# Expert-ranking pipeline of the tail stage: ordering between successive heads when the picked indices are reduced and combined on the vector engine

A Trainium2 kernel in raw Bass, reviewed for correctness before it was run.

## The reference

~~~python
import jax, jax.numpy as jnp
from jax import lax
import numpy as np
D_MODEL = 1024
BATCH = 1
SEQ = 1024
DEPTH = 1
DEC_BATCH = 8
DEC_SEQ = 4
PAST_LEN = 1024
PAGE_SIZE = 128
N_META = 16
CONV_WIDTH = 512
CONV_K = 3
N_HEADS = 8
QK_NOPE = 64
QK_ROPE = 32
QK_HEAD = QK_NOPE + QK_ROPE
V_HEAD = 64
Q_LORA = 384
KV_LORA = 256
ROPE_THETA = 10000.0
ATTN_SCALE = QK_HEAD ** -0.5
NEG_INF = -1e30
Q_BLOCK = 128
PEER_HEADS = 8
PEER_NKEYS = 128
PEER_EXPERTS = PEER_NKEYS * PEER_NKEYS
PEER_QDIM = 256
PEER_HALF = PEER_QDIM // 2
PEER_TOPK = 16
PEER_BLOCK = 256
EPS = 1e-6
IN_WIDTHS = (CONV_WIDTH, CONV_WIDTH, CONV_WIDTH, Q_LORA, KV_LORA, QK_ROPE, D_MODEL, D_MODEL)
IN_TOTAL = sum(IN_WIDTHS)
IN_OFFSETS = np.cumsum(IN_WIDTHS)[:-1].tolist()
kernel_name = 'mla_shortconv_peer_hybrid'
def rmsnorm(x, g):
    xf = x.astype(jnp.float32)
    y = xf * lax.rsqrt(jnp.mean(jnp.square(xf), axis=-1, keepdims=True) + EPS)
    return (y * g.astype(jnp.float32)).astype(x.dtype)
def rope_tables(pos):
    inv_freq = ROPE_THETA ** (-jnp.arange(0, QK_ROPE, 2, dtype=jnp.float32) / QK_ROPE)
    ang = pos.astype(jnp.float32)[:, None] * inv_freq[None, :]
    return jnp.cos(ang), jnp.sin(ang)
def apply_rope(x, cos, sin):
    xf = x.astype(jnp.float32)
    x1, x2 = xf[..., :QK_ROPE // 2], xf[..., QK_ROPE // 2:]
    return jnp.concatenate([x1 * cos - x2 * sin, x2 * cos + x1 * sin], axis=-1).astype(x.dtype)
def in_projection(h, w_in):
    return jnp.split(h @ w_in, IN_OFFSETS, axis=-1)
def short_conv(u_ext, conv_w, n_out):
    return sum(conv_w[k] * u_ext[:, k:k + n_out] for k in range(CONV_K))
def mla_queries(q_lat, cos, sin, g_q_lat, w_uq, g_q_nope, g_q_rope):
    cq = rmsnorm(q_lat, g_q_lat)
    q = jnp.einsum('blc,chd->blhd', cq, w_uq)
    qn = rmsnorm(q[..., :QK_NOPE], g_q_nope)
    qr = apply_rope(rmsnorm(q[..., QK_NOPE:], g_q_rope), cos[:, None, :], sin[:, None, :])
    return qn, qr
def mla_latent(kv_lat, kr_raw, cos, sin, g_kv_lat, g_k_rope):
    return rmsnorm(kv_lat, g_kv_lat), apply_rope(rmsnorm(kr_raw, g_k_rope), cos, sin)
def mla_keys(ckv, w_uk, g_k_nope):
    return rmsnorm(jnp.einsum('...kc,chd->...khd', ckv, w_uk), g_k_nope)
def attend(qn, qr, q_pos, kn, kr, ckv, k_pos, w_uv):
    s = (jnp.einsum('bqhd,bkhd->bhqk', qn, kn, preferred_element_type=jnp.float32)
         + jnp.einsum('bqhd,bkd->bhqk', qr, kr, preferred_element_type=jnp.float32))
    s = jnp.where(k_pos[None, :] <= q_pos[:, None], s * ATTN_SCALE, NEG_INF)
    p = jax.nn.softmax(s, axis=-1).astype(ckv.dtype)
    o_lat = jnp.einsum('bhqk,bkc->bqhc', p, ckv)
    return jnp.einsum('bqhc,chd->bqhd', o_lat, w_uv)
def prompt_attention(qn, qr, kn, kr, ckv, w_uv, with_meta):
    b, n_tot = kn.shape[:2]
    n_real = n_tot - N_META
    nb = n_real // Q_BLOCK
    pos = jnp.arange(n_tot)
    def blocks(a):
        a = a[:, a.shape[1] - n_real:]
        return jnp.moveaxis(a.reshape(b, nb, Q_BLOCK, *a.shape[2:]), 1, 0)
    def one_block(args):
        bqn, bqr, bpos = args
        return attend(bqn, bqr, bpos, kn, kr, ckv, pos, w_uv)
    out = lax.map(one_block, (blocks(qn), blocks(qr), pos[N_META:].reshape(nb, Q_BLOCK)))
    out = jnp.moveaxis(out, 0, 1).reshape(b, n_real, N_HEADS, V_HEAD)
    if with_meta:
        mp = pos[:N_META]
        meta = attend(qn[:, :N_META], qr[:, :N_META], mp, kn[:, :N_META], kr[:, :N_META], ckv[:, :N_META], mp, w_uv)
        out = jnp.concatenate([meta, out], axis=1)
    return out
def sample_attention(qn, qr, ckv_new, kr_new, pool_ckv, pool_kr, page_table, w_uk, w_uv, g_k_nope):
    dec_seq = qn.shape[1]
    q_pos = PAST_LEN + jnp.arange(dec_seq)
    k_pos = jnp.arange(PAST_LEN + dec_seq)
    def one_seq(args):
        pages, sqn, sqr, sckv, skr = args
        ckv_all = jnp.concatenate([pool_ckv[pages].reshape(-1, KV_LORA), sckv], axis=0)
        kr_all = jnp.concatenate([pool_kr[pages].reshape(-1, QK_ROPE), skr], axis=0)
        kn = mla_keys(ckv_all, w_uk, g_k_nope)
        return attend(sqn[None], sqr[None], q_pos, kn[None], kr_all[None], ckv_all[None], k_pos, w_uv)[0]
    return lax.map(one_seq, (page_table, qn, qr, ckv_new, kr_new))
def branch_merge(b_gate, conv_y, attn_heads, gate_c, gate_a, w_conv_out, w_attn_out, w_mix_out):
    conv_o = (b_gate * conv_y) @ w_conv_out
    attn_o = attn_heads.reshape(*attn_heads.shape[:-2], N_HEADS * V_HEAD) @ w_attn_out
    return (jax.nn.sigmoid(gate_c) * conv_o + jax.nn.sigmoid(gate_a) * attn_o) @ w_mix_out
def peer_block(h, w_peer_q, sub_keys, expert_u, expert_v):
    t = h.shape[0]
    q = (h @ w_peer_q).reshape(t, PEER_HEADS, 2, PEER_HALF)
    s = jnp.einsum('thcd,chnd->thcn', q, sub_keys, preferred_element_type=jnp.float32)
    s1, i1 = lax.top_k(s[:, :, 0], PEER_TOPK)
    s2, i2 = lax.top_k(s[:, :, 1], PEER_TOPK)
    cand = (s1[..., :, None] + s2[..., None, :]).reshape(t, PEER_HEADS, PEER_TOPK * PEER_TOPK)
    cidx = (i1[..., :, None] * PEER_NKEYS + i2[..., None, :]).reshape(t, PEER_HEADS, PEER_TOPK * PEER_TOPK)
    best, sel = lax.top_k(cand, PEER_TOPK)
    eidx = jnp.take_along_axis(cidx, sel, axis=-1)
    g = jax.nn.softmax(best, axis=-1).astype(h.dtype)
    a = jax.nn.gelu(jnp.einsum('thkd,td->thk', expert_u[eidx], h), approximate=False)
    return jnp.einsum('thk,thkd->td', g * a, expert_v[eidx])
def peer(h, w_peer_q, sub_keys, expert_u, expert_v):
    b, l, d = h.shape
    n = b * l
    nb = -(-n // PEER_BLOCK)
    flat = jnp.pad(h.reshape(n, d), ((0, nb * PEER_BLOCK - n), (0, 0))).reshape(nb, PEER_BLOCK, d)
    out = lax.map(lambda hb: peer_block(hb, w_peer_q, sub_keys, expert_u, expert_v), flat)
    return out.reshape(nb * PEER_BLOCK, d)[:n].reshape(b, l, d)
def setup_inputs(seed: int = 0) -> dict:
    key = jax.random.key(seed)
    ks = iter(jax.random.split(key, 40))
    nrm = lambda shape, scale: jax.random.normal(next(ks), shape, jnp.float32) * scale
    gain = lambda shape: 1.0 + 0.02 * jax.random.normal(next(ks), shape, jnp.float32)
    n_pages = PAST_LEN // PAGE_SIZE
    n_used = DEC_BATCH * n_pages
    n_phys = n_used + max(1, n_used // 4)
    page_table = jax.random.permutation(next(ks), n_phys)[:n_used].reshape(DEC_BATCH, n_pages).astype(jnp.int32)
    return {
        'x_prompt': nrm((BATCH, SEQ, D_MODEL), 1.0),
        'x_sample': nrm((DEC_BATCH, DEC_SEQ, D_MODEL), 1.0),
        'cache_ckv': nrm((DEPTH, n_phys, PAGE_SIZE, KV_LORA), 1.0),
        'cache_krope': nrm((DEPTH, n_phys, PAGE_SIZE, QK_ROPE), 1.0),
        'state_conv': nrm((DEPTH, DEC_BATCH, CONV_K - 1, CONV_WIDTH), 1.0),
        'page_table': page_table,
        'meta_tokens': nrm((N_META, D_MODEL), 1.0),
        'norm_mix': gain((DEPTH, D_MODEL)),
        'w_in': nrm((DEPTH, D_MODEL, IN_TOTAL), D_MODEL ** -0.5),
        'conv_w': nrm((DEPTH, CONV_K, CONV_WIDTH), CONV_K ** -0.5),
        'w_conv_out': nrm((DEPTH, CONV_WIDTH, D_MODEL), CONV_WIDTH ** -0.5),
        'g_q_lat': gain((DEPTH, Q_LORA)),
        'w_uq': nrm((DEPTH, Q_LORA, N_HEADS, QK_HEAD), Q_LORA ** -0.5),
        'g_q_nope': gain((DEPTH, QK_NOPE)),
        'g_q_rope': gain((DEPTH, QK_ROPE)),
        'g_kv_lat': gain((DEPTH, KV_LORA)),
        'g_k_rope': gain((DEPTH, QK_ROPE)),
        'w_uk': nrm((DEPTH, KV_LORA, N_HEADS, QK_NOPE), KV_LORA ** -0.5),
        'w_uv': nrm((DEPTH, KV_LORA, N_HEADS, V_HEAD), KV_LORA ** -0.5),
        'g_k_nope': gain((DEPTH, QK_NOPE)),
        'w_attn_out': nrm((DEPTH, N_HEADS * V_HEAD, D_MODEL), (N_HEADS * V_HEAD) ** -0.5),
        'w_mix_out': nrm((DEPTH, D_MODEL, D_MODEL), D_MODEL ** -0.5),
        'norm_ffn': gain((DEPTH, D_MODEL)),
        'w_peer_q': nrm((DEPTH, D_MODEL, PEER_HEADS * PEER_QDIM), D_MODEL ** -0.5),
        'peer_sub_keys': nrm((DEPTH, 2, PEER_HEADS, PEER_NKEYS, PEER_HALF), PEER_HALF ** -0.5),
        'peer_u': nrm((DEPTH, PEER_EXPERTS, D_MODEL), D_MODEL ** -0.5),
        'peer_v': nrm((DEPTH, PEER_EXPERTS, D_MODEL), PEER_HEADS ** -0.5),
    }
def reference(x_prompt, x_sample, cache_ckv, cache_krope, state_conv, page_table, meta_tokens, norm_mix, w_in,
              conv_w, w_conv_out, g_q_lat, w_uq, g_q_nope, g_q_rope, g_kv_lat, g_k_rope, w_uk, w_uv, g_k_nope,
              w_attn_out, w_mix_out, norm_ffn, w_peer_q, peer_sub_keys, peer_u, peer_v):
    n_batch, n_real, _ = x_prompt.shape
    n_tot = N_META + n_real
    dec_seq = x_sample.shape[1]
    cos_p, sin_p = rope_tables(jnp.arange(n_tot))
    cos_s, sin_s = rope_tables(PAST_LEN + jnp.arange(dec_seq))
    meta = jnp.broadcast_to(meta_tokens[None].astype(x_prompt.dtype), (n_batch, N_META, D_MODEL))
    xp = jnp.concatenate([meta, x_prompt], axis=1)
    xs = x_sample
    ckv_p, kr_p, conv_p, ckv_s, kr_s, conv_s = [], [], [], [], [], []
    for layer in range(DEPTH):
        r0 = N_META if layer == DEPTH - 1 else 0
        hp = rmsnorm(xp, norm_mix[layer])
        b_g, c_g, x_in, q_lat, kv_lat, kr_raw, gate_c, gate_a = in_projection(hp, w_in[layer])
        u = c_g * x_in
        u_ext = jnp.pad(u, ((0, 0), (CONV_K - 1, 0), (0, 0)))[:, r0:]
        conv_y = short_conv(u_ext, conv_w[layer], n_tot - r0)
        ckv, kr = mla_latent(kv_lat, kr_raw, cos_p, sin_p, g_kv_lat[layer], g_k_rope[layer])
        qn, qr = mla_queries(q_lat[:, r0:], cos_p[r0:], sin_p[r0:], g_q_lat[layer], w_uq[layer],
                             g_q_nope[layer], g_q_rope[layer])
        kn = mla_keys(ckv, w_uk[layer], g_k_nope[layer])
        attn = prompt_attention(qn, qr, kn, kr, ckv, w_uv[layer], r0 == 0)
        mix = branch_merge(b_g[:, r0:], conv_y, attn, gate_c[:, r0:], gate_a[:, r0:],
                           w_conv_out[layer], w_attn_out[layer], w_mix_out[layer])
        xp = xp[:, r0:] + mix
        xp = xp + peer(rmsnorm(xp, norm_ffn[layer]), w_peer_q[layer], peer_sub_keys[layer], peer_u[layer], peer_v[layer])
        ckv_p.append(ckv)
        kr_p.append(kr)
        conv_p.append(u[:, n_tot - (CONV_K - 1):])
        hs = rmsnorm(xs, norm_mix[layer])
        b_g, c_g, x_in, q_lat, kv_lat, kr_raw, gate_c, gate_a = in_projection(hs, w_in[layer])
        u_ext = jnp.concatenate([state_conv[layer], c_g * x_in], axis=1)
        conv_y = short_conv(u_ext, conv_w[layer], dec_seq)
        ckv, kr = mla_latent(kv_lat, kr_raw, cos_s, sin_s, g_kv_lat[layer], g_k_rope[layer])
        qn, qr = mla_queries(q_lat, cos_s, sin_s, g_q_lat[layer], w_uq[layer], g_q_nope[layer], g_q_rope[layer])
        attn = sample_attention(qn, qr, ckv, kr, cache_ckv[layer], cache_krope[layer], page_table,
                                w_uk[layer], w_uv[layer], g_k_nope[layer])
        mix = branch_merge(b_g, conv_y, attn, gate_c, gate_a, w_conv_out[layer], w_attn_out[layer], w_mix_out[layer])
        xs = xs + mix
        xs = xs + peer(rmsnorm(xs, norm_ffn[layer]), w_peer_q[layer], peer_sub_keys[layer], peer_u[layer], peer_v[layer])
        ckv_s.append(ckv)
        kr_s.append(kr)
        conv_s.append(u_ext[:, dec_seq:])
    return (xp, xs, jnp.stack(ckv_p), jnp.stack(kr_p), jnp.stack(conv_p),
            jnp.stack(ckv_s), jnp.stack(kr_s), jnp.stack(conv_s))
_drawn_inputs = setup_inputs
def setup_inputs(seed=0):
    import zlib
    import numpy as np
    out = dict(_drawn_inputs(seed))
    spreads = {}
    factors = {'g_q_lat': 8.0,
     'g_q_nope': 8.0,
     'g_q_rope': 35.844,
     'g_kv_lat': 3.026,
     'g_k_nope': 8.0,
     'norm_ffn': 2.843}
    for name, (base, spread) in spreads.items():
        noise = np.random.default_rng([zlib.crc32(name.encode()), seed]).standard_normal(out[name].shape)
        drawn = base * np.exp(spread * noise) if base else spread * noise
        out[name] = __import__('jax').numpy.asarray(drawn.astype(out[name].dtype))
    for name, factor in factors.items():
        out[name] = (out[name] * factor).astype(out[name].dtype)
    return out
~~~

## The kernel before

This version failed with a data race:

~~~text
RaceCondition: Single-core race (core 0)
WRITE(tl_picked) without proper synchronization with prior op READ(tl_picked) which is DVE instruction #1221, but this WRITE is only synchronized with DVE instructions through #1220.
Prior Instruction I-23834 : DVE TensorScalarPtr wait:S[tl_finished]>=20 out=[dt.uint32@tl_idx_set+96:[[1024, 128], [128, 2], [1, 16]]] in=[dt.float32@tl_picked_set:[[128, 128], [1, 32]], 128, dt.float32@tl_picked_set+64:[[128, 128], [1, 32]]] op0=AluOpType.mult reverse0=False op1=AluOpType.add reverse1=False apply_transpose=False is_tensor_scalar_addr=False is_scalar_tensor_tensor=True is_tensor_tensor_scan=False negate_second_output=False  update:S[tl_finished]++1
Current Instruction I-23836 : DVE TensorReduce wait:S[tl_picked]>=15 out=[dt.float32@tl_picked_set:[[128, 128], [1, 32]]] in=[dt.bfloat16@tl_eq_set+2048:[[4096, 128], [256, 2], [1, 16], [16, 16]]] op=AluOpType.add axis=AxisListType.X  update:S[tl_finished]++1
~~~

Parts that the change does not touch are left out, as marked.

~~~python
import itertools
from contextlib import ExitStack
import numpy as np
import concourse.bass as bass
from concourse import mybir
F32 = mybir.dt.float32
F32R = mybir.dt.float32r
BF16 = mybir.dt.bfloat16
U32 = mybir.dt.uint32
I32 = mybir.dt.int32
ALU = mybir.AluOpType
ACT = mybir.ActivationFunctionType
AX = mybir.AxisListType
P = 128
D = 1024
KD = D // P
META, SEQ = 16, 1024
NSEQ, DSEQ = 8, 4
NS = NSEQ * DSEQ
T = META + SEQ + NS
KEYS = META + SEQ
TQ = SEQ + NS
CW = 512
CT = CW // P
QL, KVL, ROPE, NOPE, VH, NH = 384, 256, 32, 64, 64, 8
QT, KT = QL // P, KVL // P
HD = NOPE + ROPE
SCALE = float(HD) ** -0.5
PAST, PAGE = 1024, 128
NPG = PAST // PAGE
SK = PAST + DSEQ
NEG = -1e30
PH, NK, TOPK = 8, 128, 16
HC = PH * 2
PICK = PH * TOPK
EPS = 1e-6
CHUNKS = [(0, 360), (360, 360), (720, 352)]
QCH = [(0, 352), (352, 352), (704, 352)]
NP = -(-TQ // P)
LAST = TQ - (NP - 1) * P
BANKS = [(0, 4), (4, 4), (8, NP - 8)]
C_ONES = 0
C_MEAN = C_ONES + P
C_KV = C_MEAN + P
C_R32 = C_KV + P
C_ID = C_R32 + P
C_SEL = C_ID + P
C_MASK = C_SEL + 4 * NS
C_SMASK = C_MASK + P + META
C_IOTA = C_SMASK + DSEQ
C_EPS = C_IOTA + P
NJ, ROWS = 6, 9
C_SUM = C_EPS + 1
C_ID4 = C_SUM + NJ * ROWS
C_BEG = C_ID4 + NS
C_ALL = C_BEG + TOPK
class Ahead:
    def __init__(self, nc, ctx, name, shape, sources):
        self.tile = ctx.enter_context(nc.sbuf_tensor(name, shape, F32))
        self.arrived = [ctx.enter_context(nc.semaphore(f"{name}_in{s}")) for s in range(2)]
# ... lines 61 to 64 left out
def norm_stage(nc, tag, X, H, K, g_dram, ahead, x_dram=None):
    with ExitStack() as ctx:
        sb = lambda n, s, d=F32: ctx.enter_context(nc.sbuf_tensor(tag + n, s, d))
        sem = lambda n: ctx.enter_context(nc.semaphore(tag + n))
        G = sb("gain", [P, KD])
        SQ = sb("sq", [P, 2, T])
        RT = sb("root", [P, T])
        SS = ctx.enter_context(nc.psum_tensor(tag + "ss", [P, 3, 512], F32))
# ... lines 73 to 114 left out
def conv_stage(nc, H, YC, weights, ahead, d):
    with ExitStack() as ctx:
        sb = lambda n, s, dt=F32: ctx.enter_context(nc.sbuf_tensor("cv_" + n, s, dt))
        sem = lambda n: ctx.enter_context(nc.semaphore("cv_" + n))
        W, w_in = weights.tile, weights.arrived
        U = sb("u", [P, T])
        US = sb("us", [P, NSEQ, 2 + DSEQ])
        BS = sb("b", [P, T])
        XS = sb("xin", [P, 2, 360])
        Y = sb("y", [P, TQ])
        CWT = sb("taps", [P, CT, 3])
        ST = sb("state", [P, CT, NSEQ, 2])
        NP_ = sb("newp", [P, CT, 2])
        NS_ = sb("news", [P, CT, NSEQ, 2])
        PS = ctx.enter_context(nc.psum_tensor("cv_ps", [P, 2, 3, 512], F32))
# ... lines 130 to 132 left out
        STEPS = 10
# ... lines 134 to 221 left out
def latent_stage(nc, H, K, YC, CQ, CKV, KR, CS, weights, ahead, out_kept, d):
    with ExitStack() as ctx:
        sb = lambda n, s, dt=F32: ctx.enter_context(nc.sbuf_tensor("lt_" + n, s, dt))
        sem = lambda n: ctx.enter_context(nc.semaphore("lt_" + n))
        NB = QT + KT + 1
        W, w_in = weights.tile, weights.arrived
        SQ = sb("sq", [P, 2, T])
        RT = sb("root", [P, 3, T])
        G = sb("gains", [P, NB])
        SW = sb("swap", [P, T])
        PS = ctx.enter_context(nc.psum_tensor("lt_ps", [P, 3, 512], F32))
        SS = ctx.enter_context(nc.psum_tensor("lt_ss", [P, 3, 512], F32))
# ... lines 234 to 315 left out
def query_stage(nc, K, CQ, CKV, KR, CS, QABS, QRS, weights, out_kept, d):
    with ExitStack() as ctx:
        sb = lambda n, s, dt=F32: ctx.enter_context(nc.sbuf_tensor("qr_" + n, s, dt))
        sem = lambda n: ctx.enter_context(nc.semaphore("qr_" + n))
        WQ, WK = 0, QT * HD
        W, w_in = weights.tile, weights.arrived
        WUT = sb("wukT", [NOPE, NH, KVL])
        G = sb("gains", [P, 2])
        S = sb("spread", [ROWS, NJ * HD])
        RAW = sb("raw", [HD, 2, NJ, 360])
        SQ = sb("sq", [HD, NJ, 360])
        RI = sb("root", [ROWS, 2, 360])
        Q = sb("q", [HD, 2, TQ])
        KH = sb("k", [NOPE, 2, T])
        SW = sb("swap", [HD, 360])
        QG = sb("qg", [NOPE, NH, NS])
        PAD = sb("pad", [1, 1])
        PS = ctx.enter_context(nc.psum_tensor("qr_ps", [P, 8, 512], F32))
        SUMS, SPREAD, ABS = 3, 5, 7
# ... lines 335 to 338 left out
        JOBS = [(False, a, n) for a, n in CHUNKS] + [(True, a, n) for a, n in QCH]
        BEHIND = ((), (), (0,), (1,), (2, 3), (4, 5))
# ... lines 341 to 376 left out
        def _(pe):
# ... lines 378 to 402 left out
            def back(h, s, j):
                query, a, n = JOBS[j]
                M = HD if query else NOPE
# ... lines 406 to 422 left out
        def _(act):
            def front(h, s, behind):
                if not known(h) or h >= 2:
                    act.wait_ge(normed, (h - 1) * NJ)
                for j, (query, a, n) in enumerate(JOBS):
                    M = HD if query else NOPE
# ... lines 429 to 440 left out
        def _(dve):
            STEPS = 4 * 3
# ... lines 443 to 473 left out
def prompt_stage(nc, K, CKV, KR, ahead, d):
    with ExitStack() as ctx:
        sb = lambda n, s, dt=F32: ctx.enter_context(nc.sbuf_tensor("pr_" + n, s, dt))
        sem = lambda n: ctx.enter_context(nc.semaphore("pr_" + n))
        Q = sb("q", [HD, 2, SEQ])
        KH = sb("k", [HD, 2, KEYS])
        WV = sb("wv", [P, KT, NH * VH])
        V = sb("v", [P, 2, 9, VH])
        PR = sb("p", [P, 2, KEYS])
        PT = sb("pt", [P, 9, P])
        MX = sb("mx", [P, 8])
        NM = sb("nm", [P, 8])
        SM = sb("sum", [P, 8])
        RI = sb("ri", [P, 8])
        O = sb("o", [P, 2, 8, VH])
        AT = sb("at", [P, NH // 2, P])
        PS = ctx.enter_context(nc.psum_tensor("pr_ps", [P, 8, 512], F32))
        BASE, SIDE, TURN, OUT = (0, 2), 4, 5, 7
# ... lines 492 to 496 left out
        NQ = SEQ // P
# ... lines 498 to 501 left out
        GR = before(NQ)
# ... lines 503 to 505 left out
        PARTS = (range(4), range(4, 9))
# ... lines 507 to 549 left out
        def _(pe):
# ... lines 551 to 577 left out
            def turn(h, s, i):
                pe.wait_ge(w_in, 16)
                pe.wait_ge(probs, h * NQ + i + 1)
                for g in range(groups(i)):
                    G_ = before(i) + g
# ... lines 583 to 632 left out
        def _(act):
# ... lines 634 to 652 left out
            def body(h, s):
                for i in range(NQ):
                    for g in range(groups(i)):
                        G_ = before(i) + g
# ... lines 657 to 668 left out
        def _(dve):
# ... lines 670 to 679 left out
            def body(h, s):
                for i in range(NQ):
                    for g in range(groups(i)):
                        G_ = before(i) + g
# ... lines 684 to 698 left out
class Cached:
    def __init__(self, nc, ctx, d):
        sb = lambda n, s, dt=F32: ctx.enter_context(nc.sbuf_tensor("ch_" + n, s, dt))
        sem = lambda n: ctx.enter_context(nc.semaphore("ch_" + n))
# ... lines 703 to 723 left out
def decode_stage(nc, K, CKV, KR, QABS, QRS, cached, ahead, d):
    with ExitStack() as ctx:
        sb = lambda n, s, dt=F32: ctx.enter_context(nc.sbuf_tensor("dc_" + n, s, dt))
        sem = lambda n: ctx.enter_context(nc.semaphore("dc_" + n))
        C, R, WK, page_in, w_in = cached.C, cached.R, cached.WK, cached.page_in, cached.w_in
        CT_ = sb("cT", [P, KT, SK])
        RT_ = sb("rT", [ROPE, SK])
        WV = sb("wuv", [P, KT, NH * VH])
        QA = sb("qa", [P, KT, NS])
        QR = sb("qr", [ROPE, NS])
        SQ = sb("sq", [P, 2, 512])
        RS = sb("rs", [NS, SK])
        L = sb("l", [NS, SK])
        PR = sb("p", [NS, SK])
        PT = sb("pt", [P, NPG + 1, NS])
        CN = sb("cn", [DSEQ, KVL])
        ST = sb("st", [NS, 4])
        AS = sb("as", [VH, NH, NS])
        OLAT = sb("olat", [P, KT, NH, NSEQ, DSEQ])
        PS = ctx.enter_context(nc.psum_tensor("dc_ps", [P, 8, 512], F32))
# ... lines 744 to 748 left out
        CK = [(0, 344), (344, 344), (688, SK - 688)]
        NC = len(CK)
        TB = 6
        STEPS = 3 * NC + 3
        NF = NH * NOPE // P
# ... lines 754 to 777 left out
        def _(pe):
            I_ = K[:, C_ID:C_ID + P]
# ... lines 780 to 961 left out
SPANS = [(0, 256), (256, 384), (640, 416)]
PARTS = [range(0, 2), range(2, 5), range(5, 9)]
RING, WRING, DIAGS = 8, 3, 4
NMAX, TMAX = 416, 4
SEGS = [(0, 1, 16, 0), (1, 3, 8, 16), (4, 4, 4, 40), (8, 8, 1, 56)]
CAND = 64
PAIR = 12
class TailWeights:
    GROUPS = 3 * KD + KD + HC
    def __init__(self, nc, ctx, d):
        self.tile = ctx.enter_context(nc.sbuf_tensor("w_tail", [P, WRING, KD + 1, P], F32))
        self.arrived = [ctx.enter_context(nc.semaphore(f"w_tail_in{s}")) for s in range(WRING)]
# ... lines 974 to 986 left out
def tail_stage(nc, K, X, H, weights, d):
    with ExitStack() as ctx:
        sb = lambda n, s, dt=F32, c=ctx: c.enter_context(nc.sbuf_tensor("tl_" + n, s, dt))
        sem = lambda n: ctx.enter_context(nc.semaphore("tl_" + n))
        W, w_in, GROUPS = weights.tile, weights.arrived, weights.GROUPS
        G = sb("gain", [P, KD])
        SG = sb("gates", [P, 2, 2, NMAX])
        IO = sb("iota", [P, TOPK, TOPK], BF16)
        BEG = sb("begin", [P, TOPK, TOPK], BF16)
        SM = sb("sum", [P, TMAX, PH])
        with ExitStack() as mixing:
            YA = sb("ya", [P, 2 * CT, NMAX], c=mixing)
            M = sb("m", [P, KD, NMAX], c=mixing)
        with ExitStack() as ranking:
            QS = sb("q", [P, 2, NMAX], c=ranking)
            S = sb("s", [P, 2, TMAX, NK], c=ranking)
            S2 = sb("s2", [P, TMAX, NK], c=ranking)
            TV = sb("tv", [P, 2, 2, TMAX, TOPK], c=ranking)
            TI = sb("ti", [P, 2, 2, TMAX, TOPK], U32, c=ranking)
            IF = sb("if", [P, 2, 2, TMAX, TOPK], c=ranking)
            DF = sb("diff", [P, TMAX, TOPK], c=ranking)
            CA = sb("cand", [P, TMAX, CAND], c=ranking)
            CB = sb("cand2", [P, TMAX, CAND], c=ranking)
            B = sb("best", [P, TMAX, TOPK], c=ranking)
            PW = sb("place", [P, TMAX, TOPK], U32, c=ranking)
            PF = sb("placef", [P, 2, TMAX, TOPK], BF16, c=ranking)
            M1 = sb("mask1", [P, TMAX, TOPK], BF16, c=ranking)
            M2 = sb("mask2", [P, TMAX, TOPK], BF16, c=ranking)
            MU = sb("mask", [P, TMAX, TOPK], U32, c=ranking)
            PI = sb("column", [P, TMAX, TOPK], U32, c=ranking)
            EQ = sb("eq", [P, 2, 2, TMAX, TOPK, TOPK], BF16, c=ranking)
            EI = sb("picked", [P, 2, TMAX, TOPK], c=ranking)
        H4 = YA
        sb("shared", [P, 2 * CT + KD, NMAX])
        UV = sb("uv", [P, RING, 2 * D])
        IDX = sb("idx", [P, 2, TMAX, PICK], U32)
        GW = sb("weight", [P, 2, TMAX, PICK])
        G8 = sb("g8", [P, PICK // 4])
        I8 = sb("idx8", [P, PICK // 4], U32)
        A = sb("a", [P, 2, PICK])
        GE = sb("ge", [P, 2, PICK])
        WP = sb("w", [P, 2, PICK])
        DG = sb("diag", [P, DIAGS, P])
        ACC = sb("acc", [P, D])
        HP = ctx.enter_context(nc.psum_tensor("tl_h", [P, D], F32))
        Y = ctx.enter_context(nc.psum_tensor("tl_y", [P, D], F32))
        F = ctx.enter_context(nc.psum_tensor("tl_f", [P, 4, 512], F32))
        landed = [sem(f"landed{r}") for r in range(RING)]
        (gain_in, ya_in, stored, tables, proj, act_took, dve_took, mset, squared, cleared, inverted, hset, found,
         ifset, cand, paired, marked, diffed, picked, finished, ranked, expo, normed, gset, spread, fourfold, turned, dot,
         gelu, weighed, diag, used, used_dve, copied) = (
            sem(n) for n in ("gain_in", "ya_in", "stored", "tables", "proj", "act_took", "dve_took", "mset", "squared",
                             "cleared", "inverted", "hset", "found", "ifset", "cand", "paired", "marked", "diffed", "picked",
                             "finished", "ranked", "expo", "normed", "gset", "spread", "fourfold", "turned", "dot",
                             "gelu", "weighed", "diag", "used", "used_dve", "copied"))
        block = ctx.enter_context(nc.Block())
        NCH = len(SPANS)
        tokens = lambda t: P if t < NP - 1 else LAST
        GATE, CONV, MIX, MEAN, PROJ, SCORE = range(6)
# ... lines 1046 to 1069 left out
        UNITS = unit(NP - 1, picks(NP - 1))
# ... lines 1071 to 1073 left out
        TICK = [8, 8, 4, 4] * KD + [12] + [8] * KD + [16] + [16] * HC + [8] * 4 + [0]
        passed = [0] + list(itertools.accumulate(TICK))
        MERGE, PAUSE, MIXING, ROOT, RANK, END = 0, 4 * KD, 4 * KD + 1, 5 * KD + 1, 5 * KD + 2, 5 * KD + 2 + HC
# ... lines 1077 to 1098 left out
        LAG_ACT, LAG_DVE, LAG_POOL = 3, 6, 8
# ... lines 1100 to 1117 left out
        def _(pool):
# ... lines 1119 to 1136 left out
            def sums(c, h, nt):
                pool.wait_ge(found, (c * HC + 2 * h + 2) * 5)
                if h:
                    pool.wait_ge(paired, (c * PH + h) * PAIR)
                for r0, rows, cols, at in SEGS:
                    shape = [P, nt, rows, cols]
# ... lines 1143 to 1147 left out
            def marks(c, h, nt):
                full = [P, nt, TOPK, TOPK]
                pool.wait_ge(ifset, c * PH + h + 1)
                if c * PH + h:
                    pool.wait_ge(picked, 2 * (c * PH + h))
                pool.tensor_copy(DF[:, 0:nt, 0:1], IF[:, h % 2, 0, 0:nt, 0:1])
                pool.tensor_tensor(DF[:, 0:nt, 1:TOPK], IF[:, h % 2, 0, 0:nt, 1:TOPK], IF[:, h % 2, 0, 0:nt, 0:TOPK - 1],
                                   ALU.subtract).then_inc(diffed, 1)
                pool.wait_ge(diffed, c * PH + h + 1)
                for side, table in enumerate((DF[:, 0:nt], IF[:, h % 2, 1, 0:nt])):
                    pool.wait_ge(marked, 2 * (c * PH + h) + side + 1)
                    e = EQ[:, h % 2, side, 0:nt]
                    pool.tensor_tensor(e, e, table.unsqueeze(3).to_broadcast(full), ALU.mult).then_inc(picked, 1)
            for c in range(NCH):
                nt = len(PARTS[c])
                for h in range(PH + 1):
                    units(due(c, RANK + 2 * h + 3, LAG_POOL))
                    if h:
                        marks(c, h - 1, nt)
                    if h < PH:
                        sums(c, h, nt)
            units(UNITS)
        @block.tensor
        def _(pe):
            I_ = K[:, C_ID:C_ID + P]
# ... lines 1173 to 1281 left out
        def _(act):
# ... lines 1283 to 1322 left out
            for c, (a, n) in enumerate(SPANS):
# ... lines 1324 to 1340 left out
                    act.wait_ge(proj, ready[c, SCORE, q])
                    if q >= 2:
                        act.wait_ge(found, (c * HC + q - 2) * 5 + 3)
                    elif c == NCH - 1:
                        act.wait_ge(cleared, 1)
                    for i0, i1, m in [(0, nt, P)] if c < NCH - 1 else [(0, nt - 1, P), (nt - 1, nt, LAST)]:
                        ins = act.activation(S[0:m, q % 2, i0:i1, :].rearrange("p a b -> p (a b)"),
                                             F[0:m, 2 + q % 2, i0 * NK:i1 * NK], ACT.Copy)
                    ins.then_inc(act_took, 1)
                def indices(h):
                    act.wait_ge(found, (c * HC + 2 * h + 2) * 5)
                    if h >= 2:
                        act.wait_ge(picked, 2 * (c * PH + h - 1))
                    for side in range(2):
                        ins = act.activation(IF[:, h % 2, side, 0:nt], TI[:, h % 2, side, 0:nt], ACT.Copy)
                    ins.then_inc(ifset, 1)
                for q in range(HC + 1):
                    units(due(c, RANK + q, LAG_ACT))
                    if q < HC:
                        act.wait_ge(proj, ready[c, PROJ, q])
                        if q >= 2:
                            act.wait_ge(proj, ready[c, SCORE, q - 2])
                        act.activation(QS[:, q % 2, 0:n], F[:, q % 2, 0:n], ACT.Copy).then_inc(act_took, 1)
                    if q:
                        scored(q - 1)
                    if q >= 3 and q % 2 == 1:
                        indices(q // 2 - 1)
                units(due(c, END + 1, LAG_ACT))
                indices(PH - 1)
                units(due(c, END + 2, LAG_DVE))
                act.wait_ge(paired, (c + 1) * PH * PAIR)
                act.activation(GW[:, c % 2, 0:nt], GW[:, c % 2, 0:nt], ACT.Exp).then_inc(expo, 1)
                if c == NCH - 1:
                    act.wait_ge(ranked, NCH)
                    for k in range(KD):
                        act.activation(H4[:, k, 0:P].rearrange("p (j n) -> p j n", n=LAST),
                                       H[:, k, META + SEQ:T].unsqueeze(1).to_broadcast([P, 4, LAST]), ACT.Copy
                                       ).then_inc(fourfold, 1)
            units(UNITS)
            keep(NP - 1)
            store(NP - 1)
        @block.vector
        def _(dve):
            def accumulate(u):
                t, i = divmod(u, PICK)
                v, w = UV[:, u % RING, D:2 * D], WP[:, t % 2, i:i + 1]
                dve.wait_ge(weighed, u + 1)
                if u == first_sum[t]:
                    if t:
                        dve.wait_ge(stored, 16 * t)
                    dve.tensor_scalar(ACC[:], v, w, None, ALU.mult).then_inc(used_dve, 1)
                else:
                    dve.wait_ge(used_dve, dve_units[u] - 1)
                    dve.scalar_tensor_tensor(ACC[:], v, w, ACC[:], ALU.mult, ALU.add).then_inc(used_dve, 1)
            def add_up(t):
                u = unit(t, picks(t) - 1)
                dve.wait_ge(used, pe_count[u])
                dve.wait_ge(used_dve, dve_units[u])
                dve.tensor_tensor(ACC[:], Y[:], ACC[:], ALU.add).then_inc(copied, 1)
            def product(u):
                t, i = divmod(u, PICK)
                if i == 0:
                    dve.wait_ge(turned, t + 1)
                dve.wait_ge(landed[u % RING], 16 * (u // RING + 1))
                dve.tensor_tensor_reduce(UV[:, u % RING, 0:D], UV[:, u % RING, 0:D], HP[:],
                                         1.0, 0.0, ALU.mult, ALU.add, A[:, t % 2, i:i + 1]).then_inc(dot, 1)
                if u >= 2 and by_dve(u - 2):
                    accumulate(u - 2)
                if t and i == 1 and first_sum[t - 1] is not None:
                    add_up(t - 1)
            units = follow(product)
            def search(c, q, nt):
                at, s = (c * HC + q) * 5, q % 2
                slot_ = q // 2 % 2
                dve.wait_ge(act_took, act_count[c, SCORE, q])
                if q >= 4 and s == 0:
                    dve.wait_ge(cand, c * PH + q // 2 - 1)
                    dve.wait_ge(ifset, c * PH + q // 2 - 1)
                for i in range(nt):
                    ins = dve.max(TV[:, slot_, s, i, 0:8], S[:, s, i, :])
                ins.then_inc(found, 1)
                dve.wait_ge(found, at + 1)
                for i in range(nt):
                    ins = dve.max_index(TI[:, slot_, s, i, 0:8], TV[:, slot_, s, i, 0:8], S[:, s, i, :])
                ins.then_inc(found, 1)
                for i in range(nt):
                    ins = dve.match_replace(S2[:, i, :], TV[:, slot_, s, i, 0:8], S[:, s, i, :], -3e38)
                ins.then_inc(found, 1)
                dve.wait_ge(found, at + 3)
                for i in range(nt):
                    ins = dve.max(TV[:, slot_, s, i, 8:16], S2[:, i, :])
                ins.then_inc(found, 1)
                dve.wait_ge(found, at + 4)
                for i in range(nt):
                    ins = dve.max_index(TI[:, slot_, s, i, 8:16], TV[:, slot_, s, i, 8:16], S2[:, i, :])
                ins.then_inc(found, 1)
            def pairs(c, h, nt):
                at = (c * PH + h) * PAIR
                full = [P, nt, TOPK, TOPK]
                pf, pw, m1, m2, mu = PF[:, 0, 0:nt], PW[:, 0:nt], M1[:, 0:nt], M2[:, 0:nt], MU[:, 0:nt]
                dve.wait_ge(cand, c * PH + h + 1)
                for i in range(nt):
                    ins = dve.max(B[:, i, 0:8], CA[:, i, :])
                ins.then_inc(paired, 1)
                dve.wait_ge(paired, at + 1)
                for i in range(nt):
                    dve.max_index(PW[:, i, 0:8], B[:, i, 0:8], CA[:, i, :])
                    ins = dve.match_replace(CB[:, i, :], B[:, i, 0:8], CA[:, i, :], -3e38)
                ins.then_inc(paired, 1)
                dve.wait_ge(paired, at + 2)
                for i in range(nt):
                    ins = dve.max(B[:, i, 8:16], CB[:, i, :])
                ins.then_inc(paired, 1)
                dve.wait_ge(paired, at + 3)
                for i in range(nt):
                    ins = dve.max_index(PW[:, i, 8:16], B[:, i, 8:16], CB[:, i, :])
                ins.then_inc(paired, 1)
                dve.wait_ge(paired, at + 4)
                dve.tensor_copy(pf, pw).then_inc(paired, 1)
                dve.tensor_tensor(GW[:, c % 2, 0:nt, h * TOPK:(h + 1) * TOPK], B[:, 0:nt],
                                  B[:, 0:nt, 0:1].to_broadcast([P, nt, TOPK]), ALU.subtract).then_inc(paired, 1)
                dve.wait_ge(paired, at + 5)
                dve.tensor_scalar(m1, pf, 16.0, 2.0, ALU.is_lt, ALU.mult).then_inc(paired, 1)
                dve.tensor_scalar(m2, pf, 56.0, 3.0, ALU.is_lt, ALU.mult).then_inc(paired, 1)
                dve.wait_ge(paired, at + 7)
                dve.scalar_tensor_tensor(m1, pf, 40.0, m1, ALU.is_lt, ALU.add).then_inc(paired, 1)
                if h >= 2:
                    dve.wait_ge(finished, 3 * (c * PH + h - 1))
                dve.tensor_tensor(EQ[:, h % 2, 0, 0:nt], pf.unsqueeze(2).to_broadcast(full),
                                  BEG[:].unsqueeze(1).to_broadcast(full), ALU.is_ge).then_inc(marked, 1)
                dve.wait_ge(paired, at + 9)
                dve.scalar_tensor_tensor(mu, m1, 4.0, m2, ALU.mult, ALU.add).then_inc(paired, 1)
                dve.wait_ge(paired, at + 10)
                dve.tensor_tensor(PI[:, 0:nt], pw, mu, ALU.bitwise_and).then_inc(paired, 1)
                dve.wait_ge(paired, at + 11)
                dve.tensor_copy(PF[:, 1, 0:nt], PI[:, 0:nt]).then_inc(paired, 1)
                dve.wait_ge(paired, at + 12)
                dve.tensor_tensor(EQ[:, h % 2, 1, 0:nt], PF[:, 1, 0:nt].unsqueeze(2).to_broadcast(full),
                                  IO[:].unsqueeze(1).to_broadcast(full), ALU.is_equal).then_inc(marked, 1)
            def finish(c, h, nt):
                for side in range(2):
                    dve.wait_ge(picked, 2 * (c * PH + h) + side + 1)
                    dve.tensor_reduce(EI[:, side, 0:nt], EQ[:, h % 2, side, 0:nt].rearrange("p t j k -> p t k j"), AX.X, ALU.add
                                      ).then_inc(finished, 1)
                dve.wait_ge(finished, 3 * (c * PH + h) + 2)
                dve.scalar_tensor_tensor(IDX[:, c % 2, 0:nt, h * TOPK:(h + 1) * TOPK], EI[:, 0, 0:nt], float(NK),
                                         EI[:, 1, 0:nt], ALU.mult, ALU.add).then_inc(finished, 1)
            dve.tensor_copy(IO[:], K[:, C_IOTA:C_IOTA + TOPK].unsqueeze(2).to_broadcast([P, TOPK, TOPK])
                            ).then_inc(tables, 1)
            dve.tensor_copy(BEG[:], K[:, C_BEG:C_BEG + TOPK].unsqueeze(2).to_broadcast([P, TOPK, TOPK])
                            ).then_inc(tables, 1)
            dve.wait_ge(tables, 2)
            dve.wait_ge(gain_in, 16)
            for c, (a, n) in enumerate(SPANS):
                nt = len(PARTS[c])
                for ob in range(KD):
                    g = SG[:, ob % 2, :, 0:n]
                    for j in range(2):
                        units(due(c, MERGE + ob * 4 + 2 + j, LAG_DVE))
                        dve.wait_ge(act_took, act_count[c, GATE, ob * 4 + j])
                        dve.wait_ge(proj, ready[c, CONV, ob * 4 + 2 + j])
                        dve.scalar_tensor_tensor(g[:, j], g[:, j], 1.0, F[:, 2 + j, 0:n], ALU.add, ALU.mult
                                                 ).then_inc(dve_took, 1)
                    dve.wait_ge(dve_took, dve_count[c, CONV, ob * 4 + 3])
                    dve.tensor_tensor(M[:, ob, 0:n], g[:, 0], g[:, 1], ALU.add).then_inc(mset, 1)
                for ob in range(KD):
                    units(due(c, MIXING + ob, LAG_DVE))
                    x = X[:, ob, META + a:META + a + n]
                    dve.wait_ge(proj, ready[c, MIX, ob])
                    dve.scalar_tensor_tensor(x, F[:, ob % 3, 0:n], 0.5, x, ALU.mult, ALU.add).then_inc(dve_took, 1)
                units(due(c, ROOT, LAG_DVE))
                dve.wait_ge(act_took, act_count[c, MEAN, 0])
                dve.reciprocal(M[:, 0, 0:n], M[:, 0, 0:n]).then_inc(inverted, 1)
                dve.wait_ge(inverted, c + 1)
                for k in range(KD):
                    dve.scalar_tensor_tensor(H[:, k, META + a:META + a + n], X[:, k, META + a:META + a + n], G[:, k:k + 1],
                                             M[:, 0, 0:n], ALU.mult, ALU.mult).then_inc(hset, 1)
                dve.wait_ge(hset, (c + 1) * KD)
                if c == NCH - 1:
                    dve.memset(S[:, :, nt - 1, :], 0.0).then_inc(cleared, 1)
                for q in range(HC):
                    units(due(c, RANK + q + 1, LAG_DVE))
                    search(c, q, nt)
                    if q >= 3 and q % 2 == 1:
                        pairs(c, q // 2 - 1, nt)
                    if q >= 5 and q % 2 == 1:
                        finish(c, q // 2 - 2, nt)
                units(due(c, END + 2, LAG_DVE))
                pairs(c, PH - 1, nt)
                finish(c, PH - 2, nt)
                units(due(c, END + 4, LAG_DVE))
                finish(c, PH - 1, nt)
                dve.wait_ge(finished, 3 * (c + 1) * PH)
                last = c == NCH - 1
                if last:
                    for j in range(4):
                        r, p = slice(j * LAST, (j + 1) * LAST), slice(j * PICK // 4, (j + 1) * PICK // 4)
                        dve.tensor_copy(I8[r, :], IDX[0:LAST, c % 2, nt - 1, p]).then_inc(spread, 1)
                dve.sem_inc(ranked, 1)
                sums = SM[:, 0:nt, :]
                w = GW[:, c % 2, 0:nt].rearrange("p t (h k) -> p t h k", k=TOPK)
                dve.wait_ge(expo, c + 1)
                dve.tensor_reduce(sums, w, AX.X, ALU.add).then_inc(normed, 1)
                dve.wait_ge(normed, 3 * c + 1)
                dve.reciprocal(sums, sums).then_inc(normed, 1)
                dve.wait_ge(normed, 3 * c + 2)
                dve.tensor_tensor(w, w, sums.unsqueeze(3).to_broadcast([P, nt, PH, TOPK]), ALU.mult).then_inc(normed, 1)
                dve.wait_ge(normed, 3 * c + 3)
                if last:
                    for j in range(4):
                        r, p = slice(j * LAST, (j + 1) * LAST), slice(j * PICK // 4, (j + 1) * PICK // 4)
                        dve.tensor_copy(G8[r, :], GW[0:LAST, c % 2, nt - 1, p]).then_inc(spread, 1)
                    dve.wait_ge(spread, 8)
                dve.sem_inc(gset, 1)
            units(UNITS)
def build(nc, d):
    with ExitStack() as ctx:
        X = ctx.enter_context(nc.sbuf_tensor("X", [P, KD, T], F32))
        with ExitStack() as trunk:
            K = trunk.enter_context(nc.sbuf_tensor("K", [P, C_ALL], F32))
            const_in = trunk.enter_context(nc.semaphore("const_in"))
            with nc.Block() as block:
                @block.sync
                def _(sp):
                    sp.dma_start(K[:], d["const"]).then_inc(const_in, 16)
                    sp.wait_ge(const_in, 16)
            with ExitStack() as normed:
                H = normed.enter_context(nc.sbuf_tensor("H", [P, KD, T], F32))
                w_tail = TailWeights(nc, normed, d)
                with ExitStack() as mid:
                    YC = mid.enter_context(nc.sbuf_tensor("YC", [P, CT, TQ], F32))
                    QABS = mid.enter_context(nc.sbuf_tensor("QABS", [P, KT, NSEQ, NH, DSEQ], F32))
                    QRS = mid.enter_context(nc.sbuf_tensor("QRS", [ROPE, NSEQ, NH, DSEQ], F32))
                    CKV = mid.enter_context(nc.sbuf_tensor("CKV", [P, KT, T], F32))
                    KR = mid.enter_context(nc.sbuf_tensor("KR", [P, T], F32))
                    with ExitStack() as heads:
                        CQ = heads.enter_context(nc.sbuf_tensor("CQ", [P, QT, T], F32))
                        CS = heads.enter_context(nc.sbuf_tensor("CS", [P, 2, T], F32))
                        out_kept = heads.enter_context(nc.semaphore("out_kept"))
                        w_head = Ahead(nc, heads, "w_head", [P, 2, QT * HD + KT * NOPE], d["w_head"])
                        with ExitStack() as first:
                            w_lat = Ahead(nc, first, "w_lat", [P, 2, KD, P], d["w_lat"])
                            with ExitStack() as conv:
                                w_conv = Ahead(nc, conv, "w_conv", [P, 2, 3, KD, P],
                                               [d["w_conv"][s].rearrange("a p k n -> p a k n") for s in range(2)])
                                norm_stage(nc, "n1_", X, H, K, d["g_mix"], w_conv, x_dram=d["x"])
                                conv_stage(nc, H, YC, w_conv, w_lat, d)
                            latent_stage(nc, H, K, YC, CQ, CKV, KR, CS, w_lat, w_head, out_kept, d)
                        query_stage(nc, K, CQ, CKV, KR, CS, QABS, QRS, w_head, out_kept, d)
                    with ExitStack() as pages:
                        cached = Cached(nc, pages, d)
                        prompt_stage(nc, K, CKV, KR, cached, d)
                        decode_stage(nc, K, CKV, KR, QABS, QRS, cached, w_tail, d)
                tail_stage(nc, K, X, H, w_tail, d)
def constants():
    K = np.zeros((P, C_ALL), np.float32)
    r = np.arange(P)
    K[:, C_ONES:C_ONES + P] = 1
    K[:, C_MEAN:C_MEAN + P] = 1 / D
    K[:, C_KV:C_KV + P] = 1 / KVL
    K[:, C_R32:C_R32 + P] = (r[:, None] // ROPE == r[None] // ROPE) / ROPE
    spread = np.zeros((ROWS, NJ * HD), np.float32)
    for j in range(NJ):
        for row, lo, hi in [(j, 0, NOPE)] if j < 3 else [(2 * j - 3, 0, NOPE), (2 * j - 2, NOPE, HD)]:
            K[lo:hi, C_SUM + j * ROWS + row] = 1 / (hi - lo)
            spread[row, j * HD + lo:j * HD + hi] = 1
    K[:, C_ID:C_ID + P] = np.eye(P)
    for f in range(4):
        K[:, C_SEL + f * NS:C_SEL + (f + 1) * NS] = ((2 * f + r[:, None] // NOPE) == np.arange(NS)[None] // DSEQ) / NOPE
    K[:, C_MASK:C_MASK + P + META] = np.where(np.arange(P + META)[None] <= r[:, None] + META, 0, NEG)
    K[:NS, C_SMASK:C_SMASK + DSEQ] = np.where(np.arange(DSEQ)[None] <= np.arange(NS)[:, None] % DSEQ, 0, NEG)
    K[:, C_IOTA:C_IOTA + P] = r[None]
    K[:, C_EPS] = EPS
    K[:, C_BEG:C_BEG + TOPK] = [at + r * cols for _, rows, cols, at in SEGS for r in range(rows)]
    K[:, C_ID4:C_ID4 + NS] = r[:, None] % NS == np.arange(NS)[None]
    pos = np.concatenate([np.arange(KEYS), np.tile(PAST + np.arange(DSEQ), NSEQ)]).astype(np.float32)
    freq = np.float32(10000.0) ** (-np.arange(0, ROPE, 2, dtype=np.float32) / np.float32(ROPE))
    ang = pos[None, :] * freq[:, None]
    c, s = np.cos(ang).astype(np.float32), np.sin(ang).astype(np.float32)
    cs = np.stack([np.tile(np.concatenate([c, c]), (4, 1)), np.tile(np.concatenate([-s, s]), (4, 1))], 1)
    return K, np.ascontiguousarray(cs), spread
def kernel(**inputs):
# ... lines 1623 to 1638 left out
    feeds = {
# ... lines 1640 to 1648 left out
        "w_lat": np.concatenate([blocks(wQ), blocks(wKV), blocks(np.tile(wKR, (1, 4)))]),
        "g_lat": np.concatenate([cols(a["g_q_lat"][0]), cols(a["g_kv_lat"][0]),
                                 np.tile(a["g_k_rope"][0], 4)[:, None]], 1),
# ... lines 1652 to 1668 left out
    for name, x in feeds.items():
        x = np.ascontiguousarray(x)
        arrays["in_" + name] = x
        d[name] = nc.dram_tensor("in_" + name, x.shape, mybir.dt.from_np(x.dtype), kind="ExternalInput").ap()
    outs = {"o_y": (TQ, D), "o_ckv": (P, KT, T), "o_kr": (ROPE, T), "o_convp": (P, CT, 2),
            "o_convs": (P, CT, NSEQ, 2)}
    for name, shape in outs.items():
        d[name] = nc.dram_tensor(name, shape, F32, kind="ExternalOutput").ap()
    s_attn = nc.dram_tensor("s_attn", (NH, VH, TQ), F32)
    d["s_attn"] = s_attn.ap()
    d["s_yc"] = nc.dram_tensor("s_yc", (P, CT, TQ), F32).ap()
    d["s_q"] = nc.dram_tensor("s_q", (NH, HD, SEQ), F32).ap()
    d["s_k"] = nc.dram_tensor("s_k", (NH, NOPE, KEYS), F32).ap()
# ... lines 1682 to 1694 left out
~~~

## The change

Each head's sixteen chosen experts are decoded from a place in the 64-entry candidate list. The vector engine builds two comparison masks, GpSimd multiplies them by row differences and column indices, and `finish` sums the masks into `EI` and combines both sides into `IDX`. `EI` is single-buffered, so each `finish` now waits on `finished` until every earlier `finish` is complete before it overwrites `EI`. The rest of the deferred, double-buffered scheme stays as it was.

~~~diff
--- before.py
+++ after.py
@@ -1477,8 +1477,10 @@
                 dve.wait_ge(paired, at + 12)
                 dve.tensor_tensor(EQ[:, h % 2, 1, 0:nt], PF[:, 1, 0:nt].unsqueeze(2).to_broadcast(full),
                                   IO[:].unsqueeze(1).to_broadcast(full), ALU.is_equal).then_inc(marked, 1)
             def finish(c, h, nt):
+                if c * PH + h:
+                    dve.wait_ge(finished, 3 * (c * PH + h))
                 for side in range(2):
                     dve.wait_ge(picked, 2 * (c * PH + h) + side + 1)
                     dve.tensor_reduce(EI[:, side, 0:nt], EQ[:, h % 2, side, 0:nt].rearrange("p t j k -> p t k j"), AX.X, ALU.add
                                       ).then_inc(finished, 1)
~~~

## The check

The check is the build for the chip, then a run in the instruction-level simulator with its race detector on. The run must end, and the outputs must be finite and agree with the reference within bounds. The ways it can end:

A. it passes
B. a data race: two accesses to the same memory (SBUF, PSUM or DRAM) that nothing orders, a PSUM bank conflict among them
C. a semaphore race: a wait that different increments can meet, or an increment or clear that is not ordered with a wait and can change what the wait sees
D. deadlock or hang: instructions wait on each other for ever, whether the build finds the cycle, the simulator stops, or the run times out
E. NaN or inf turns up in an output or on the way
F. wrong values: finite, but they differ from the reference by more than the check allows
G. a read of memory that was never written or still holds another tile's data, or an access out of bounds
H. the build refuses the kernel: no space, an operand or instruction that the hardware rules do not allow, or a check of the builder such as low-precision accumulation
I. the chip stops the program with an error

## The review, before the run

**The reported race.** `finish` increments `finished` three times: two reduces and one combine that reads both halves of `EI`. Before call number N = c*PH+h, exactly 3N increments have been issued, all by the vector engine. The new wait `3 * (c * PH + h)` therefore covers the previous combine.

For (0,7) it asks for 21. The old code had only reached 20 there, which matches the report. Earlier heads were hidden by the `3 * (c * PH + h - 1)` wait inside `pairs`, which runs before `finish(h-1)`. Both `EI[:, 0]` and `EI[:, 1]` are now protected. The wait depends only on earlier instructions of the same queue, so it cannot hang. N = 0 has no predecessor.

**EQ.** `pairs(c,h)` writes slot h%2 after `finish(c,h-2)`, under the `finished` wait for h >= 2. For h = 0 and 1 of a later chunk, `dve.wait_ge(finished, 3 * (c + 1) * PH)` has closed the previous chunk. GpSimd multiplies in place after `marked` 2N+side+1, and the reduce waits for `picked` 2N+side+1. The counts match.

**DF and IF.** `marks` waits for `picked` 2N before rewriting `DF`, and for `diffed` before reading it. ACT's `indices(h)` waits for `picked` 2(N-1), which covers `marks(h-2)`, the last reader of that slot. Across chunks, its `found` wait follows the last `finish`, which waited for GpSimd.

**TV and TI.** `search` waits for `cand` and `ifset` at c*PH+h-1, covering head h-2. For the first two heads of a chunk, the previous chunk's `pairs` and `finish` carry the order.

**pairs.** There are twelve `paired` increments, equal to `PAIR`. The waits at +1, 2, 3, 4, 5, 7, 9, 10, 11 and 12 each cover the operand read next. The mask reads that increment `marked` precede later waited increments in the same queue. `CA` is rewritten after `paired` (c*PH+h)*12. For h = 0 the `found` wait follows the previous chunk's last `pairs`.

**Aliased storage.** The ranking tiles total 25,088 bytes per partition, inside the 26,624 of `shared`, and overlay `YA` and `M`. The next chunk's `M` writes come after the full `finished` wait. `ranked`, which ACT awaits before writing `H4`, also follows it. The `YA` load lies in omitted lines, so its wait cannot be read.

**Progress.** Pool runs `marks(h-1)` then `sums(h)`. The first needs `pairs(h-1)`, at q = 2h+1. The second needs searches through 2h+1 and the same pairs. DVE's `finish(h-1)` comes at q = 2h+3, so nothing waits on itself. At the end, `marks(7)` needs `pairs(7)`, issued before DVE's `END + 4` units. Interleaving with gathers in chunks 1 and 2 depends on the omitted `due`.

**Values.** Mask values are 15, 7, 3 and 0 for the four segments, and the offsets 16, 40 and 56 fit the AND. The prefix sum of `DF` over `pf >= BEG[j]` telescopes to the row's index. All magnitudes are at most 127, exact in bf16, and the reduce writes fp32. The short last tile is zeroed in `S` before use, so its idle partitions hold finite data.

**Index and weight reuse.** `IDX` and `GW` alternate by c%2. Chunk 2 rewrites the slot of chunk 0, whose gathers precede the `landed` waits of many later products.

**Least trusted place.** The second and third chunks deserve the least trust. The reported run stopped at the end of chunk 0, so ranking beside gathers, and the `YA` reload over the ranking tiles, were not reached there. In the visible code every hazard is closed.

Chances: A 0.66, B 0.16, C 0.02, D 0.06, E 0.01, F 0.06, G 0.02, H 0.005, I 0.005.

Forecast: A

## The result

The version deadlocked.

~~~text
DeadlockException: Deadlock detected!
simulate(): machine quiescent with 55 timeline(s) still parked — deadlock:
  core 0 I-14251: parked on DeviceAcquire { device: Engine { engine: PE, component: WAIT_STAGE }, role: OTHER, parts: DeviceParts { mask: 65535, mode: 0 } }
  core 0 I-14251: parked on SemWait { wait: SyncWait { sync_type: semaphore, id: 229, ant_name: Some("tl_diag"), wait_mode: sem_ge_imm, wait_value: Some(442), wait_reg: None }, receive_overhead_ns: 29 }
  core 0 I-14252: parked on DeviceAcquire { device: Engine { engine: PE, component: WAIT_STAGE }, role: OTHER, parts: DeviceParts { mask: 65535, mode: 0 } }
  core 0 I-14254: parked on DeviceAcquire { device: Engine { engine: PE, component: WAIT_STAGE }, role: OTHER, parts: DeviceParts { mask: 65535, mode: 0 } }
  core 0 I-14255: parked on DeviceAcquire { device: Engine { engine: PE, component: WAIT_STAGE }, role: OTHER, parts: DeviceParts { mask: 65535, mode: 0 } }
  core 0 I-14257: parked on DeviceAcquire { device: Engine { engine: PE, component: WAIT_STAGE }, role: OTHER, parts: DeviceParts { mask: 65535, mode: 0 } }
  core 0 I-14258: parked on DeviceAcquire { device: Engine { engine: PE, component: WAIT_STAGE }, role: OTHER, parts: DeviceParts { mask: 65535, mode: 0 } }
  core 0 I-14260: parked on DeviceAcquire { device: Engine { engine: PE, component: WAIT_STAGE }, role: OTHER, parts: DeviceParts { mask: 65535, mode: 0 } }
  core 0 I-14261: parked on DeviceAcquire { device: Engine { engine: PE, component: WAIT_STAGE }, role: OTHER, parts: DeviceParts { mask: 65535, mode: 0 } }
  core 0 I-14263: parked on DeviceAcquire { device: Engine { engine: PE, component: ISSUE_QUEUE }, role: OTHER, parts: DeviceParts { mask: 65535, mode: 0 } }
  core 0 I-20016: parked on SemWait { wait: SyncWait { sync_type: semaphore, id: 219, ant_name: Some("tl_ranked"), wait_mode: sem_ge_imm, wait_value: Some(3), wait_reg: None }, receive_overhead_ns: 8 }
  core 0 I-20017: parked on DeviceAcquire { device: Engine { engine: Activation, component: WAIT_STAGE }, role: OTHER, parts: DeviceParts { mask: 65535, mode: 0 } }
  core 0 I-20018: parked on DeviceAcquire { device: Engine { engine: Activation, component: WAIT_STAGE }, role: OTHER, parts: DeviceParts { mask: 65535, mode: 0 } }
  core 0 I-20019: parked on DeviceAcquire { device: Engine { engine: Activation, component: WAIT_STAGE }, role: OTHER, parts: DeviceParts { mask: 65535, mode: 0 } }
  core 0 I-20020: parked on DeviceAcquire { device: Engine { engine: Activation, component: WAIT_STAGE }, role: OTHER, parts: DeviceParts { mask: 65535, mode: 0 } }
[cut]
~~~

## The repair

A later version passed the same check. Against the failing version:

~~~diff
--- before.py
+++ after.py
@@ -1365,18 +1365,19 @@
                         scored(q - 1)
                     if q >= 3 and q % 2 == 1:
                         indices(q // 2 - 1)
                 units(due(c, END + 1, LAG_ACT))
                 indices(PH - 1)
                 units(due(c, END + 2, LAG_DVE))
                 act.wait_ge(paired, (c + 1) * PH * PAIR)
                 act.activation(GW[:, c % 2, 0:nt], GW[:, c % 2, 0:nt], ACT.Exp).then_inc(expo, 1)
                 if c == NCH - 1:
+                    units(due(c, END + 4, LAG_DVE))
                     act.wait_ge(ranked, NCH)
                     for k in range(KD):
                         act.activation(H4[:, k, 0:P].rearrange("p (j n) -> p j n", n=LAST),
                                        H[:, k, META + SEQ:T].unsqueeze(1).to_broadcast([P, 4, LAST]), ACT.Copy
                                        ).then_inc(fourfold, 1)
             units(UNITS)
             keep(NP - 1)
             store(NP - 1)
         @block.vector
~~~

## Why

**What stopped.** The trace shows ACT parked on `tl_ranked` with `wait_value: Some(3)`. `NCH = len(SPANS)` is 3, and the only ACT wait of that form printed is `act.wait_ge(ranked, NCH)`, under `if c == NCH - 1:`. The last chunk was therefore being processed. PE was parked on `tl_diag` at 442. The listing is cut before any DVE line.

**Code order on ACT, last chunk.** ACT runs `units(due(c, END + 2, LAG_DVE))`, then waits for `paired`, then issues the `Exp`. It then reaches `act.wait_ge(ranked, NCH)`. Its remaining per-expert work stands behind that wait, in `units(UNITS)`.

**Code order on DVE, last chunk.** After `units(due(c, END + 2, LAG_DVE))` come `pairs(c, PH - 1, nt)` and `finish(c, PH - 2, nt)`. Next comes `units(due(c, END + 4, LAG_DVE))`, then `finish(c, PH - 1, nt)`, and only then `dve.sem_inc(ranked, 1)`. There is one such increment per chunk, so 3 needs this one.

**The cycle.** ACT waits for an increment that DVE issues after its units up to END + 4. ACT itself has issued its units only up to END + 2. DVE's units depend on later links of the same chain. `product(u)` waits for `landed`, and when `by_dve(u - 2)` holds it calls `accumulate(u - 2)`, which waits for `weighed` at u - 1.

If ACT's units feed `weighed`, DVE cannot run far past ACT in units for which `by_dve(u - 2)` holds. The semaphore list runs `dot`, `gelu`, `weighed`, `diag`, and the Trainium skill's "ScalarE: Activation LUTs" page puts gelu on ScalarE. PE waiting on `diag` fits the same halted chain. `UV` has `RING` = 8 slots, which would also bound how far ahead units can run; the wait that frees a slot is in omitted lines.

**The distance.** Counting `TICK`, END is index 58, and entries 58 to 61 are 8 each. `passed` therefore grows by 16 between END + 2 and END + 4. How `due` turns ticks into units is in omitted lines. If it spread chunk 1's 3 × 128 units evenly over the 572 ticks, the gap would be about 11 units.

**Not the change.** The new `dve.wait_ge(finished, 3 * (c * PH + h))` needs only increments from earlier DVE instructions. The repair keeps it and passes. The earlier version stopped at the race in `finish(0, 7)`: the prior instruction's wait for 20 is 3·6 + 2, and the current one's wait for 15 is 2·7 + 1. The ACT wait in the last chunk lies beyond that point and was already in the code. That the earlier version would have hung there too is not run.

**The repair.** It adds `units(due(c, END + 4, LAG_DVE))` on ACT directly before the wait. ACT then issues every unit that DVE must finish before `ranked`, so the wait no longer holds back its own producer. This mirrors the existing pair in which ACT runs units to END + 2 before waiting for `paired`, and DVE does the same before `pairs(c, PH - 1, nt)`. It cures the cycle, and no other line differs from the failing version.

**Not settled.** The evidence does not show which DVE or GpSimd instruction was parked, which engine increments `diag`, or how many units separated ACT from DVE.

## On a chip

It should hang on a chip as well if, as inferred above, ACT waits on a semaphore whose increment stands behind work that needs ACT. This rests on the code and on the Trainium skill's "Debugging Trainium Hangs" page, which lists unsatisfiable semaphore waits among the usual causes; no chip run is shown.

## The review in hindsight

The review was right that the new wait closes the `EI` race and cannot hang by itself, and it named the later chunks as least trusted.

The fault passed at "`ranked`, which ACT awaits before writing `H4`, also follows it." The wait was used only as proof of ordering for aliased storage. Whether ACT could afford to stop there was assumed.

The paragraph on progress traced GpSimd against DVE and concluded "so nothing waits on itself", without giving ACT a turn. It even cited DVE's `END + 4` units.

Printed code showed the mismatch. ACT's last `units` call before `act.wait_ge(ranked, NCH)` is for END + 2, while DVE runs units to END + 4 before `dve.sem_inc(ranked, 1)`. `TICK` shows 16 ticks between the two points. The sentence "In the visible code every hazard is closed" went too far. The omitted `due` and producer lines left the exact distance unknown.

## What to carry to other kernels

When engines interleave a background pipeline with a foreground phase, list every cross-engine foreground wait. Before each one, check that the waiting engine has issued all of its own background work on which the signalling engine depends before its increment. A wait that proves safe ordering still needs this separate progress check. When a change cures a race that stopped the run early, review the code beyond that point as untested.
